# Rebalancing of the two fast block multiplications of the feed-forward part: how operand sums are formed, which PSUM banks the early products use, and when vector work is issued

A Trainium2 kernel in Tile, reviewed for correctness before it was run.

## The reference

~~~python
import math
import jax, jax.numpy as jnp
from jax import lax
import numpy as np
D_MODEL = 2048
BATCH = 1
SEQ = 512
DEPTH = 1
CHUNK = 64
LEFT_CHUNKS = 8
BAND = LEFT_CHUNKS + 1
MIX_WIDTH = D_MODEL
ATTN_WIDTH = MIX_WIDTH // 2
POOL_WIDTH = MIX_WIDTH - ATTN_WIDTH
HEAD_DIM = 128
N_HEADS = ATTN_WIDTH // HEAD_DIM
REL_CLIP = 128
POOL_WINDOWS = (2, 4, 8, 16)
N_POOL_GROUPS = len(POOL_WINDOWS)
POOL_GROUP = POOL_WIDTH // N_POOL_GROUPS
IN_WIDTH = 3 * ATTN_WIDTH + POOL_WIDTH
D_FF = 5632
CONV_WIDTH = 3
NORM_EPS = 1e-6
kernel_name = "hybrid_chunked_attn_multiscale_pool_convffn"
def rms_norm(x, g):
    xf = x.astype(jnp.float32)
    y = xf * lax.rsqrt(jnp.mean(xf * xf, axis=-1, keepdims=True) + NORM_EPS)
    return (y * g.astype(jnp.float32)).astype(x.dtype)
def _band_bias_index():
    q_pos = np.arange(CHUNK) + LEFT_CHUNKS * CHUNK
    k_pos = np.arange(BAND * CHUNK)
    rel = np.clip(q_pos[:, None] - k_pos[None, :], -REL_CLIP, REL_CLIP)
    return (rel + REL_CLIP).astype(np.int32)
def chunked_attention(q, k, v, rel_bias):
    B, S, H, Dh = q.shape
    N = S // CHUNK
    qc = q.reshape(B, N, CHUNK, H, Dh)
    pad = ((0, 0), (LEFT_CHUNKS * CHUNK, 0), (0, 0), (0, 0))
    kc = jnp.pad(k, pad).reshape(B, N + LEFT_CHUNKS, CHUNK, H, Dh)
    vc = jnp.pad(v, pad).reshape(B, N + LEFT_CHUNKS, CHUNK, H, Dh)
    scale = 1.0 / math.sqrt(Dh)
    scores = jnp.concatenate(
        [jnp.einsum('bnqhd,bnkhd->bnhqk', qc, kc[:, j:j + N],
                    preferred_element_type=jnp.float32) for j in range(BAND)],
        axis=-1) * scale
    bias = rel_bias.astype(jnp.float32)[:, _band_bias_index()]
    scores = scores + bias[None, None]
    key_chunk = np.repeat(np.arange(BAND), CHUNK)
    valid = (jnp.arange(N)[:, None] + key_chunk[None, :]) >= LEFT_CHUNKS
    scores = jnp.where(valid[None, :, None, None, :], scores, jnp.float32(-1e30))
    probs = jax.nn.softmax(scores, axis=-1).astype(v.dtype)
    out = 0.0
    for j in range(BAND):
        out = out + jnp.einsum('bnhqk,bnkhd->bnqhd',
                               probs[..., j * CHUNK:(j + 1) * CHUNK], vc[:, j:j + N])
    return out.reshape(B, S, H, Dh)
def multiscale_pool(u, pool_w, pool_scale):
    B, S, _ = u.shape
    uf = u.astype(jnp.float32)
    cs = jnp.cumsum(uf, axis=1)
    pos_count = jnp.arange(1, S + 1, dtype=jnp.float32)
    groups = []
    for g, w in enumerate(POOL_WINDOWS):
        sl = slice(g * POOL_GROUP, (g + 1) * POOL_GROUP)
        csg = cs[..., sl]
        shifted = jnp.pad(csg, ((0, 0), (w, 0), (0, 0)))[:, :S]
        count = jnp.minimum(pos_count, jnp.float32(w))[None, :, None]
        groups.append((csg - shifted) / count - uf[..., sl])
    pooled = jnp.stack(groups, axis=2).astype(u.dtype)
    mixed = jnp.einsum('bsgc,gcd->bsgd', pooled, pool_w).reshape(B, S, POOL_WIDTH)
    return mixed * pool_scale
def causal_dwconv(u, conv_w, conv_b):
    S = u.shape[1]
    up = jnp.pad(u, ((0, 0), (CONV_WIDTH - 1, 0), (0, 0)))
    out = conv_b
    for t in range(CONV_WIDTH):
        out = out + up[:, t:t + S] * conv_w[t]
    return out
def setup_inputs(seed: int = 0) -> dict:
    key = jax.random.key(seed)
    ks = jax.random.split(key, 16)
    f32 = jnp.float32
    nrm = lambda k, shape, s: jax.random.normal(k, shape, f32) * s
    gain = lambda k, n: 1.0 + 0.02 * jax.random.normal(k, (DEPTH, n), f32)
    return {
        "x": nrm(ks[0], (BATCH, SEQ, D_MODEL), 1.0),
        "pre_mix_g": gain(ks[1], D_MODEL),
        "w_in": nrm(ks[2], (DEPTH, D_MODEL, IN_WIDTH), D_MODEL ** -0.5),
        "rel_bias": nrm(ks[3], (DEPTH, N_HEADS, 2 * REL_CLIP + 1), 0.1),
        "pool_w": nrm(ks[4], (DEPTH, N_POOL_GROUPS, POOL_GROUP, POOL_GROUP), POOL_GROUP ** -0.5),
        "pool_scale": gain(ks[5], POOL_WIDTH),
        "w_o": nrm(ks[6], (DEPTH, MIX_WIDTH, D_MODEL), MIX_WIDTH ** -0.5),
        "post_mix_g": gain(ks[7], D_MODEL),
        "pre_ffn_g": gain(ks[8], D_MODEL),
        "w_up": nrm(ks[9], (DEPTH, D_MODEL, 2 * D_FF), D_MODEL ** -0.5),
        "conv_w": nrm(ks[10], (DEPTH, CONV_WIDTH, 2 * D_FF), CONV_WIDTH ** -0.5),
        "conv_b": nrm(ks[11], (DEPTH, 2 * D_FF), 0.01),
        "w_down": nrm(ks[12], (DEPTH, D_FF, D_MODEL), D_FF ** -0.5),
        "post_ffn_g": gain(ks[13], D_MODEL),
    }
def reference(x, pre_mix_g, w_in, rel_bias, pool_w, pool_scale, w_o, post_mix_g,
              pre_ffn_g, w_up, conv_w, conv_b, w_down, post_ffn_g):
    B, S, _ = x.shape
    for l in range(DEPTH):
        h = rms_norm(x, pre_mix_g[l])
        z = h @ w_in[l]
        q = z[..., :ATTN_WIDTH].reshape(B, S, N_HEADS, HEAD_DIM)
        k = z[..., ATTN_WIDTH:2 * ATTN_WIDTH].reshape(B, S, N_HEADS, HEAD_DIM)
        v = z[..., 2 * ATTN_WIDTH:3 * ATTN_WIDTH].reshape(B, S, N_HEADS, HEAD_DIM)
        u = z[..., 3 * ATTN_WIDTH:]
        a = chunked_attention(q, k, v, rel_bias[l]).reshape(B, S, ATTN_WIDTH)
        p = multiscale_pool(u, pool_w[l], pool_scale[l])
        m = jnp.concatenate([a, p], axis=-1) @ w_o[l]
        x = x + rms_norm(m, post_mix_g[l])
        h = rms_norm(x, pre_ffn_g[l])
        up = causal_dwconv(h @ w_up[l], conv_w[l], conv_b[l])
        y = (jax.nn.gelu(up[..., :D_FF], approximate=True) * up[..., D_FF:]) @ w_down[l]
        x = x + rms_norm(y, post_ffn_g[l])
    return x
_drawn_inputs = setup_inputs
def setup_inputs(seed=0):
    import zlib
    import numpy as np
    out = dict(_drawn_inputs(seed))
    spreads = {}
    factors = {'pre_mix_g': 3.249,
     'rel_bias': 5.425,
     'pool_scale': 3.342,
     'post_mix_g': 3.428,
     'pre_ffn_g': 3.434,
     'conv_b': 6.831,
     'post_ffn_g': 4.813}
    for name, (base, spread) in spreads.items():
        noise = np.random.default_rng([zlib.crc32(name.encode()), seed]).standard_normal(out[name].shape)
        drawn = base * np.exp(spread * noise) if base else spread * noise
        out[name] = __import__('jax').numpy.asarray(drawn.astype(out[name].dtype))
    for name, factor in factors.items():
        out[name] = (out[name] * factor).astype(out[name].dtype)
    return out
~~~

## The kernel before

This version passed the check below.

Parts that the change does not touch are left out, as marked.

~~~python
import math
from contextlib import ExitStack
import concourse.bass as bass
import concourse.tile as tile
from concourse import mybir
from concourse._compat import with_exitstack
from concourse.masks import make_identity
F32 = mybir.dt.float32
F32R = mybir.dt.float32r
AF = mybir.ActivationFunctionType
ALU = mybir.AluOpType
AX = mybir.AxisListType
P = 128
S = 512
D = 2048
NT = S // P
KD = D // P
CHUNK = 64
HEADS = 8
DH = 128
ATTN = HEADS * DH
WINDOWS = (2, 4, 8, 16)
F = 5632
KF = F // P
EPS = 1e-6
WARM = 9
NU = KF // 2
EARLY = 5
PAIRED = EARLY - 1
CU = 4
AHEAD = 3
T = S // 2
SCALE = 1.0 / math.sqrt(DH)
PAD = 16
V_PREMIX = 0
V_POSTMIX = V_PREMIX + KD
V_PREFFN = V_POSTMIX + KD
V_PSCALE = V_PREFFN + KD
V_CONV = V_PSCALE + 8
V_ALL = V_CONV + 4 * 2 * KF
# ... lines 41 to 44 left out
class Weights:
    def __init__(self, specs, load, ahead):
        self.specs, self.load, self.ahead, self.tiles, self.used = specs, load, ahead, [], 0
    def prefetch(self, n=None):
        upto = min(len(self.specs), self.used + (self.ahead if n is None else n))
        while len(self.tiles) < upto:
            self.tiles.append(self.load(*self.specs[len(self.tiles)]))
    def get(self, name, ahead=None):
        assert self.specs[self.used][0] == name, (self.specs[self.used][0], name)
        self.used += 1
# ... lines 55 to 59 left out
def encoder_layer(ctx: ExitStack, tc: tile.TileContext, x, xT, vecs, rel, post_mix, post_ffn,
# ... lines 61 to 63 left out
    const = ctx.enter_context(tc.tile_pool(name="const", bufs=1))
    phase = ctx.enter_context(ExitStack())
    big = phase.enter_context(tc.tile_pool(name="big", bufs=1))
    mixing = ctx.enter_context(ExitStack())
    acc = mixing.enter_context(tc.tile_pool(name="acc", bufs=1))
    psum = ctx.enter_context(tc.tile_pool(name="psum", bufs=1, space=bass.MemoryType.PSUM))
    singles = ctx.enter_context(ExitStack())
    def upper(name, stack):
        return stack.enter_context(tc.tile_pool(name=name, bufs=1, space=bass.MemoryType.PSUM, reuse_waits="tile"))
    upper_pool = upper("psb", singles)
    dram = ctx.enter_context(tc.tile_pool(name="dram", bufs=1, space=bass.MemoryType.DRAM))
    cycle = list(range(8))
    def bank(name, at=None):
# ... lines 77 to 80 left out
        return pool.tile([P, 512], F32, tag=f"ps{at}", bufs=1, name=name)
    def acc8(name, which, dt=F32):
        return acc.tile([P, 2048], dt, tag="acc" + which, bufs=2, name=name)
    def raw4(name):
        return big.tile([P, 1024], F32, tag="raw", bufs=6, name=name)
    def w4(name):
        return big.tile([P, 1024], F32R, tag="w4", bufs=8, name=name)
    vec = const.tile([P, V_ALL], F32, name="vec")
    nc.sync.dma_start(vec[:, :V_CONV], vecs[:, :V_CONV])
    ident = const.tile([P, P], F32, name="ident")
    make_identity(nc, ident)
    ones = const.tile([P, 1], F32, name="ones")
    nc.vector.memset(ones, 1.0)
    early = const.tile([P, P], F32, name="early")
    nc.vector.memset(early, 0.0)
    table = const.tile([P, 1], F32, name="table")
    nc.scalar.activation(table, ones, AF.Copy)
    mhalf = const.tile([P, NT], F32, name="mhalf")
# ... lines 99 to 102 left out
    def col(v, i):
        return vec[:, v + i:v + i + 1]
    def split(hi, lo, src, scale=None):
        if scale is None:
            rounded = nc.scalar.activation(hi, src, AF.Copy)
# ... lines 108 to 112 left out
        return rounded.ins
    def load_w(name, src, a, b, ring=w4):
        n = a * b
        raw, hi, lo = raw4(name + "r"), ring(name + "h"), ring(name + "l")
        load_w.last = nc.sync.dma_start(raw[:, :n].rearrange("p (a b) -> p a b", a=a), src).ins
        split(hi[:, :n], lo[:, :n], raw[:, :n])
        return tuple(v[:, :n].rearrange("p (a b) -> p a b", a=a) for v in (hi, lo))
    def mm3(ps, l, r, first, last):
        nc.tensor.matmul(ps, l[0], r[0], start=first, stop=False)
        nc.tensor.matmul(ps, l[0], r[1], start=False, stop=False)
        nc.tensor.matmul(ps, l[1], r[0], start=False, stop=last)
    def whole(name):
        return big.tile([P, 8 * S], F32R, tag="hT", bufs=4, name=name)
    def hT4(name, shape):
        return whole(name).rearrange("p (s a b) -> p s a b", s=2, a=shape)
    def factor8(v, a):
        return v.rearrange("p (a s b) -> p s a b", s=2, a=a)
    def blk(hT, kb, sl=slice(None)):
        return tuple(hT[kb // 4][:, part, kb % 4, sl] for part in range(2))
    def part(w, *idx):
# ... lines 133 to 166 left out
    wo_sum = {i: dram.tile([ATTN, ATTN], F32, name=f"wo_sum{i}") for i in (5, 7, 6, 3)}
    wo_factor = {1: wo_quarter(0, 0), 2: wo_quarter(0, 1), 4: wo_quarter(1, 1), **wo_sum}
    WO_ORDER = 1, 2, 6, 7, 4, 5, 3
# ... lines 170 to 173 left out
    def wo_sums():
        def piece(src, r):
            return src[r * 256:(r + 1) * 256, :]
        steps = [(5, wo_quarter(1, 1), 0), (7, wo_quarter(0, 0), 0), (5, wo_quarter(1, 0), 1), (7, wo_quarter(1, 0), 1),
# ... lines 178 to 189 left out
    R = const.tile([P, S], F32, name="R")
    rt = const.tile([P, NT], F32, name="rt")
    const.tile([P, 40], F32, name="place")
# ... lines 193 to 221 left out
    with tc.tile_pool(name="p1", bufs=2, reuse_waits="tile") as p1:
        def t512(tag, dt=F32, bufs=2):
            return p1.tile([P, S], dt, tag=tag, bufs=bufs, name=tag)
# ... lines 225 to 234 left out
        recip = p1.tile([P, len(WINDOWS), PAD], F32, name="recip", bufs=1)
# ... lines 236 to 239 left out
        pth = p1.tile([P, 1408], F32R, tag="pth", bufs=1, name="pth")
        ptl = p1.tile([P, 1408], F32R, tag="ptl", bufs=1, name="ptl")
        PT_AT, PT_Q = (0, 512, 896, 1152), (0, P, 2 * P, 2 * P)
# ... lines 243 to 287 left out
        def scores(h):
# ... lines 289 to 295 left out
            for t in range(NT):
# ... lines 297 to 301 left out
                nm = p1.tile([P, 1], F32, tag="st", bufs=16, name="nm")
                nc.vector.tensor_reduce(nm, s[:, :n], axis=AX.X, op=ALU.max, negate=True)
                sm = p1.tile([P, 1], F32, tag="st", bufs=16, name="sm")
                nc.scalar.activation(s[:, :n], s[:, :n], AF.Exp, bias=nm, accum_out=sm)
                rs = p1.tile([P, 1], F32, tag="st", bufs=16, name="rs")
# ... lines 307 to 331 left out
        def pool_keep(g, j, ps):
            w = WINDOWS[g]
            u = p1.tile([P, PAD + S], F32, tag="u", bufs=2, name="u")
# ... lines 335 to 337 left out
            while step < w:
                nxt = p1.tile([P, PAD + S], F32, tag="us", bufs=2, name="us")
# ... lines 340 to 343 left out
            edge = p1.tile([P, PAD], F32, tag="uf", bufs=2, name="uf")
# ... lines 345 to 411 left out
        GROUPS = (0, 4), (4, 2), (6, 2)
# ... lines 413 to 430 left out
        def mf(i, k0, n, v):
            put(wo_f[i], k0, n, v)
        def at(f, kb, sl=slice(None)):
            return tuple(f[kb // 4][:, half, kb % 4, sl] for half in range(2))
        def second(k0, n):
# ... lines 436 to 472 left out
        X = new_banks("mx", 0)
# ... lines 474 to 481 left out
    NC = (NU - 2) // CU
    H, C = S // 2, D // 2
    gd = [[dram.tile([P, CU, 2, H], F32, name=f"gd{c}_{i}") for i in range(2)] for c in range(NC)]
    gd_last = [dram.tile([P, 2, S], F32, name=f"gd{u}") for u in (NU - 2, NU - 1)]
    sums = {n: dram.tile([2 * P, C], F32, name=f"sum{n}") for n in ("11", "16", "53", "74", "57")}
    ctx.enter_context(tc.tile_pool(name="edge", bufs=1, side="right")).tile([P, 56], F32, name="edge")
    pr = ctx.enter_context(tc.tile_pool(name="pr", bufs=2, side="right", reuse_waits="tile"))
    ps_ = phase.enter_context(tc.tile_pool(name="side", bufs=1, side="right", reuse_waits="tile"))
    later, turns = {}, {}
    def side(name):
        return ps_.tile([P, S], F32, tag="side", bufs=1, name=name)
    def right_tile(tag, name, dt=F32R):
        n = turns[tag] = turns.get(tag, -1) + 1
        if later and n % (2 + LATER[tag]) >= 2:
            return later[tag](name, dt)
        return pr.tile([P, CU, S], dt, tag=tag, bufs=2, name=name)
    LATER = {"raw1": 1, "wh": 2, "wl": 1}
    def raw1(name, dt=F32):
        return right_tile("raw1", name, dt)
    def in_turn(dest, src):
        with tc.issue_after(in_turn.last):
            in_turn.last = nc.sync.dma_start(dest, src).ins
        return in_turn.last
    in_turn.last = load_w.last
    def w_block(j, l, c=0, cs=slice(0, C)):
        r = 256 * CU * c
        return w_down[r:r + 256 * CU, l * C + cs.start:l * C + cs.stop].rearrange(
            "(u j p) n -> p u j n", j=2, p=P)[:, :, j, :]
    wd_sum = {i: dram.tile([P, CU, C], F32, name=f"wd_sum{i}") for i in (5, 7, 6, 4)}
    def wd_sums():
        for n, src, add in ((5, w_block(0, 0), 0), (7, w_block(0, 1), 0), (5, w_block(0, 1), 1), (7, w_block(1, 1), 1),
                            (6, wd_sum[5], 0), (6, w_block(1, 1), 1), (4, wd_sum[6], 0), (4, w_block(1, 0), 1)):
            for u in range(CU):
                if add:
                    with tc.issue_after(factors.last_add):
                        nc.gpsimd.dma_start(wd_sum[n][:, u, :], src[:, u, :], accum_op=ALU.add)
                else:
                    with tc.issue_after(factors.last_load):
                        nc.sync.dma_start(wd_sum[n][:, u, :], src[:, u, :])
                yield
    def right(c, cc):
        cs = slice(cc * S, (cc + 1) * S)
        def load(j, l, ring=None):
            b = (ring or (later["raw2"] if j else raw1))(f"b{j}{l}")
            (nc.sync.dma_start if c > 1 else in_turn)(b, w_block(j, l, c, cs))
            return b
        def first_chunk(i):
            if i in (1, 2):
                return ahead.pop((cc, i), None) or load(i - 1, 0, raw1)
            b = (raw1 if i in (7, 3) else later["raw2"])(f"b{i}")
            in_turn(b, w_block(1, 1, c, cs) if i == 3 else wd_sum[i][:, :, cs])
            return b
        b = {}
        order = yield
        while True:
            i = order
            if i < 0 and c:
                b[11] = load(0, 0)
            elif i < 0:
                ahead[cc, -i] = first_chunk(-i)
            if i < 0:
                order = yield
                continue
            if c == 0:
                v = first_chunk(i)
            else:
                for jl in {1: (11, 12), 5: (11, 12), 7: (22,), 6: (22,), 3: (22,), 2: (21,), 4: (21,)}[i]:
                    if jl not in b:
                        b[jl] = load(jl // 10 - 1, jl % 10 - 1)
                for n, into, other in ((5, 11, 12), (7, 12, 22), (6, 11, 22), (4, 21, 11)):
                    if i == n:
                        nc.vector.tensor_add(b[into], b[into], b[other])
                v = b[{1: 11, 5: 11, 7: 12, 6: 11, 2: 21, 3: 22, 4: 21}[i]]
            if not later and len(firsts) < 2:
                pair = whole("b").rearrange("p (s u n) -> p s u n", s=2, u=CU)
                hi, lo = pair[:, 0], pair[:, 1]
            else:
                hi, lo = right_tile("wh", "bh"), right_tile("wl", "bl")
            split(hi, lo, v)
            order = yield hi, lo
    ORDER, LAST_ORDER = (1, 5, 7, 6, 2, 3, 4), (1, 2, 5, 7, 6, 3, 4)
# ... lines 563 to 565 left out
    DEST = {1: "16", 5: "57", 7: "57", 6: "16", 2: "11", 3: "53", 4: "74"}
    ADDED = {2: 1, 3: 5, 4: 7}
    kept, begun, ahead = {}, set(), {}
    def multiply(l, r):
        ps = [bank(f"p{t}") for t in range(2)]
        for u in range(CU):
            for t in range(2):
# ... lines 573 to 593 left out
    x2d = [dram.tile([P, D], F32, name=f"x2d{t}") for t in range(2, NT)]
    def hold(tag, name, dt=F32R):
        return pr.tile([P, CU, S], dt, tag=tag, bufs=2, name=name)
# ... lines 597 to 600 left out
    class Factors:
        AHEAD, LOOK = 4, 6
        def __init__(self):
# ... lines 604 to 607 left out
            for k in range(EARLY - 1, n):
                late = [(k - 1, 6), (k - 1, 3)]
                if k < EARLY:
                    o = [(k, 4), (k, 5), (k + 1, 4), (k, 7)]
                elif k == n - 1:
                    o = [(k, 4), (k, 1), (k, 5), (k, 2), *late, (k, 6), (k, 7)]
                else:
                    o = [(k, 4), (k, 1), (k, 2), *late, (k, 5), (k, 7)][k == EARLY:]
                self.order += o
            self.order += [(n - 1, 3)]
            self.last = n - 1
            self.alone = *range(EARLY), n - 1
            self.raw, self.made, self.loaded, self.used = {}, [], 0, 0
            self.held = {"x": [], "r": []}
            self.homes = []
        def block(self, k, m, kh):
            return w_up[k // 2, k % 2, m, kh]
        def source(self, k, i):
            if i == 1:
                return "y"
            if i == 2:
                return "z"
            if i == 7:
                return "v" if k < EARLY else "y"
            if i in (6, 3) and k in (2, 3):
                return "v"
            return "w" if i == 4 and k in self.alone else "x"
        LOADS = {"x": (1, 1), "w": (1, 1), "y": (0, 0), "z": (0, 1), "v": (1, 0), "u": (0, 1)}
        def ahead(self, k, v):
            self.raw[k, "x"] = v
            nc.sync.dma_start(v, self.block(k, 1, 1))
            self.add(k, "x", 1, 0)
        def load(self, k, i):
            what = "u" if i == 3 and k in (1, 2, 3, 4) else self.source(k, i)
            if (k, what) in self.raw:
                return True
            in_x = what == "x" and k >= 2 or what == "w" and k == self.last
            held, n = (self.held["x"], 3) if in_x else (self.held["r"], 6)
            if len(held) >= n and held[-n] in self.raw:
                return False
            if in_x and p3 is None:
                return False
            held.append((k, what))
            v = raw_x("wx") if in_x else raw4("w" + what)
            self.last_load = in_turn(v, self.block(k, *self.LOADS[what]))
            self.raw[k, what] = v
            if what == "x" and k in self.alone:
                self.add(k, "x", 1, 0)
            if what == "v":
                self.add(k, "v", 0, 0)
            return True
        def add(self, k, what, m, kh):
            self.last_add = nc.gpsimd.dma_start(self.raw[k, what], self.block(k, m, kh), accum_op=ALU.add).ins
        def make(self, k, i):
            early, what = k < EARLY, self.source(k, i)
            v = self.raw[k, what]
            if i == 6 and k in (2, 3):
                nc.vector.tensor_add(v, v, self.raw.pop((k, "w")))
            if i == 3 and k:
                nc.vector.tensor_add(v, v, self.raw.pop((k, "u" if early else "z")))
            hi, lo = self.homes.pop(0) if self.homes else (w4("wfh"), w4("wfl"))
            split(hi, lo, v)
            if i == 4 and k not in self.alone:
                self.add(k, "x", 1, 0)
            elif i == 1 and not early:
                self.add(k, "y", 1, 0)
            elif i == 5 and k not in (2, 3):
                self.add(k, "x", 0, 0)
            elif i == 6 and not k:
                self.add(k, "x", 0, 1)
            elif not (i == 6 or i == 2 and not early or i in (4, 7) and k in (2, 3)):
                del self.raw[k, what]
            self.made.append(tuple(v.rearrange("p (a b) -> p a b", a=8) for v in (hi, lo)))
        def prefetch(self, n):
            upto = self.used + n + max(0, 2 - self.used)
            while n > 0 and len(self.made) < min(len(self.order), upto):
                self.look(upto + self.LOOK)
                self.make(*self.order[len(self.made)])
            if n > 0:
                self.look(upto + self.LOOK)
        def begin(self, homes):
            self.homes = homes
            while self.homes:
                self.look(len(self.made) + 1)
                self.make(*self.order[len(self.made)])
        def look(self, upto):
            while self.loaded < min(len(self.order), upto) and self.load(*self.order[self.loaded]):
                self.loaded += 1
        def get(self, n=AHEAD):
            self.used += 1
            self.prefetch(0)
            self.prefetch(n)
            v, self.made[self.used - 1] = self.made[self.used - 1], None
            return v
    def flat(v):
        return v.rearrange("p a b -> p (a b)")
    p3, factors = None, Factors()
    banks, gates, zs, t57, pairs = {}, {}, {}, {}, None
    end = factors.last
    def raw_x(name):
        return p3.tile([P, 1024], F32, tag="x", bufs=3, name=name)
    HOMES = {(0, "12"): 4, (1, "12"): 5, (2, "12"): 6, (3, "12"): 7, (4, "12"): 3,
             (0, "57"): 0, (1, "57"): 1, (2, "57"): 0, (3, "57"): 2,
             (0, "6"): 2, (1, "6"): 4, (2, "6"): 4,
             (0, "34"): 2, (1, "34"): 0, (2, "34"): 5, (3, "34"): 1}
    def half_bank(k, i):
        tag = {5: "57", 7: "57", 1: "12", 2: "12", 6: "6", 3: "34", 4: "34"}[i]
        if (k, i) == (3, 6):
            return banks[2, "6"][0], slice(T, S)
        if (k, tag) not in banks:
            banks[k, tag] = bank(f"q{tag}_{k}", HOMES[k, tag]),
        return banks[k, tag][0], slice(T, S) if i in (7, 2, 4) else slice(0, T)
    def pair_bank(k, i):
        tag = "57" if i in (5, 7) else "34"
        if (k, tag) not in banks:
            n = 2 if tag == "57" else k % 2
            banks[k, tag] = pairs.tile([P, 2, S], F32, tag=f"pair{n}", bufs=1, name=f"q{tag}_{k}")
        return banks[k, tag][:, int(i in (7, 4)), :]
    def begin_z(k):
        z = zs[k] = flat(new_z())
        q12 = banks.pop((k, "12"))[0]
        nc.scalar.activation(z[:, 3 * T:], q12[:, :T], AF.Copy)
        nc.vector.tensor_add(z[:, :T], q12[:, T:], z[:, 3 * T:])
    def begin_one(k):
        z, q1 = flat(new_z()), banks.pop((k, "1"))
        zs[k] = z
        nc.scalar.activation(z[:, 3 * T:], q1[:, :T], AF.Copy)
        nc.vector.tensor_add(z[:, 3 * T:], q1[:, T:], z[:, 3 * T:])
    def begin_two(k):
        z, q2 = zs[k], banks.pop((k, "2"))
        nc.vector.tensor_add(z[:, :T], q2[:, :T], z[:, 3 * T:])
        nc.vector.tensor_add(z[:, :T], q2[:, T:], z[:, :T])
    def keep_pair(k):
        q57 = banks.pop((k, "57"))
        t57[k] = v = side("t57").rearrange("p (a b) -> p a b", a=2)
        copied = nc.scalar.activation(v, q57[:, :, :T], AF.Copy).ins
        return copied, nc.vector.tensor_add(v, q57[:, :, T:], v).ins
    def finish_six(k):
        z, q6, t = zs[k], banks.pop((k, "6")), t57.pop(k)
        v2 = z[:, 3 * T:]
        for half in range(2):
# ... lines 749 to 752 left out
    def done_bank(k, tag):
        return banks.pop((k, tag))[0]
    def begin_first():
        a, b = zs[0] = R, side("z0")
        q12 = done_bank(0, "12")
        nc.scalar.activation(b[:, T:], q12[:, :T], AF.Copy)
        nc.vector.tensor_add(a[:, :T], q12[:, T:], b[:, T:])
    def keep_first():
        a, b = zs[0]
        q6, q57 = done_bank(0, "6"), done_bank(0, "57")
        nc.vector.tensor_add(b[:, T:], q6[:, :T], b[:, T:])
        nc.vector.tensor_add(a[:, T:], q57[:, :T], b[:, T:])
        nc.vector.tensor_add(b[:, :T], q57[:, T:], b[:, T:])
        nc.vector.tensor_add(b[:, T:], q57[:, :T], b[:, :T])
    def keep_six(k):
        if k not in zs:
            begin_z(k)
        z = zs[k]
        if k == 3:
            q6 = done_bank(2, "6")[:, T:]
        elif k == 2:
            q6 = banks[2, "6"][0]
        else:
            q6 = done_bank(k, "6")
        q57, v2 = done_bank(k, "57"), z[:, 3 * T:]
        nc.vector.tensor_add(v2, q6[:, :T], v2)
        nc.vector.tensor_add(z[:, T:3 * T].rearrange("p (a b) -> p a b", a=2),
                             q57.rearrange("p (a b) -> p a b", a=2),
                             v2[:, None, :].to_broadcast([P, 2, T]))
        nc.vector.tensor_add(v2, q57[:, :T], z[:, 2 * T:3 * T])
    def both(f, kb):
        return f[kb // 4][:, :, kb % 4, :]
    def seven(k, i):
        w = factors.get(Factors.AHEAD - {(end - 1, 5): 1, (end - 1, 7): 2}.get((k, i), 0))
        if k < PAIRED or k == PAIRED and i < 3:
            ps, half = half_bank(k, i)
            for kb in range(8):
                mm3(ps[:, half], part(w, kb), at(h_f[i], kb), kb == 0, kb == 7)
            return
        if i in (1, 2, 6):
            ps = banks[k, str(i)] = bank(f"q{i}_{k}", int(i == 2))
        else:
            ps = pair_bank(k, i)
# ... lines 796 to 812 left out
    with tc.tile_pool(name="p2", bufs=1, reuse_waits="tile") as p2:
        ssq = p2.tile([P, NT, 4], F32, name="ssq")
        ssq2 = p2.tile([P, NT, 2], F32, name="ssq2")
        rms = [[p2.tile([P, 1], F32, name=f"r{n}{t}") for t in range(NT)] for n in "mx"]
# ... lines 817 to 856 left out
        def load_x(t):
            xs = hold_rows("wl", f"x{t}")
            for j in range(2):
                nc.sync.dma_start(xs[j], x[(2 * t + j) * P:(2 * t + j + 1) * P, :])
            return xs
        def norm(t, j, xs, engines):
            v, r = m[2 * t + j], rms[0][2 * t + j]
            rstd2(r, ssq[:, 2 * t + j, :])
            for c in range(2):
                cs = slice(c * C, (c + 1) * C)
                nc.vector.scalar_tensor_tensor(v[:, cs], v[:, cs], r, xs[j][:, cs], op0=ALU.mult, op1=ALU.add)
                nc.scalar.activation(xs[j][:, cs], v[:, cs], AF.Square, accum_out=ssq2[:, 2 * t + j, c:c + 1])
            r = rms[1][2 * t + j]
            rstd2(r, ssq2[:, 2 * t + j, :])
            xn = hold("wh", f"xn{t}{j}", F32).rearrange("p a b -> p (a b)")
            for c in range(2):
                cs = slice(c * C, (c + 1) * C)
                if engines[c] == "A":
                    nc.scalar.activation(xn[:, cs], v[:, cs], AF.Copy, scale=r)
                else:
                    nc.vector.tensor_scalar_mul(xn[:, cs], v[:, cs], r)
            nc.sync.dma_start(x2d[j] if t else out[j * P:(j + 1) * P, :], v)
            return xn
        def turned(t, xn, first):
            h = [acc8(f"h{k}{t}", "AB"[t]).rearrange("p (a b) -> p a b", a=8) for k in range(2)]
            for q in range(8):
                ps = bank(f"xt{t}_{q}", first + q % (3 if t else 4))
                for i in range(2):
                    for j in range(2):
                        at_ = i * T + j * P
                        nc.tensor.transpose(ps[:, at_:at_ + P], xn[j][:, (2 * q + i) * P:(2 * q + i + 1) * P], ident)
                for i in range(2):
                    kb = 2 * q + i
                    nc.scalar.activation(h[kb // 8][:, kb % 8, :], ps[:, i * T:(i + 1) * T], AF.Copy,
                                         scale=col(V_PREFFN, kb))
                if t == 0 and q % 2:
# ... lines 893 to 897 left out
        for n, first_bank in ((2, 4), (6, 0), (7, 4), (4, 0)):
            B = new_banks(f"m{n}", first_bank)
# ... lines 900 to 903 left out
            if n == 7:
                xs = load_x(0)
                early_x = hold("raw1", "wx", F32).rearrange("p (j a) b -> p j (a b)", j=2)
                for k in range(2):
                    factors.ahead(k, early_x[:, k, :])
        xn = [norm(0, j, xs, "AA") for j in range(2)]
        xs = load_x(1)
        gT = [[eight(f"gT0{k}") for k in range(2)], None]
        turning = turned(0, xn, 4)
        for n in (5, 3):
            B = new_banks(f"m{n}", 4 if n == 5 else 0)
            for cc in range(2):
                late = (lambda q: h0.append(next(turning))) if n == 3 else None
                h0, ps = [], [B[cc, t] for t in range(2)]
                if (n, cc) == (3, 0):
                    late_h = whole("gT10")
                    homes = late_h.rearrange("p (i s n) -> p i s n", i=2, s=2)
                    factors.begin([(homes[:, i, 0, :], homes[:, i, 1, :]) for i in range(2)])
                if (n, cc) == (3, 1):
                    xn = []
                    def after(t):
                        mixed(3, 1, t, ps[t])
                        xn.append(norm(1, t, xs, "AA"))
                    wo_last(ps, late, after)
                    continue
                wo_product(n, cc, ps, late)
                for t in range(2):
                    mixed(n, cc, t, ps[t])
        gT[1] = [eight("gT10", late_h), eight("gT11")]
        h_f = {1: gT[0][0], 2: gT[0][1], 5: gT[1][0], 3: gT[1][1]}
        turning = turned(1, xn, 0)
        for k, i in factors.order[:2 * EARLY]:
            seven(k, i)
            if (k, i) == (1, 1):
                begin_first()
            for _ in range({(3, 1): 2, (3, 2): 3, (4, 1): 3}.get((k, i), 0)):
                h1 = next(turning)
        h0 = h0[-1]
        for i, tag in ((7, "wl"), (6, "wh"), (4, "raw1")):
            h_f[i] = hold_factor(tag, f"h{i}")
        def pieces(op):
            return [op(*(h[k][:, k0:k0 + 4, :] for k in range(2) for h in (h0, h1))) for k0 in (0, 4)]
        def combine(i, op):
            for k0, v in zip((0, 4), pieces(op)):
                put(h_f[i], k0, 4, v)
        def minus(a, b, out):
            nc.vector.tensor_sub(out, a, b)
            return out
        def minus_sum(a, b, out):
            nc.vector.scalar_tensor_tensor(out, a, -1.0, b, op0=ALU.mult, op1=ALU.subtract)
            return out
        rest = iter(factors.order[2 * EARLY:])
        combine(5, lambda b11, b12, b21, b22: minus(b11, b12, b11))
        combine(7, lambda b11, b12, b21, b22: minus(b22, b12, b12))
        seven(*next(rest))
        combine(6, lambda b11, b12, b21, b22: minus_sum(b11, b22, b11))
        pieces(lambda b11, b12, b21, b22: minus_sum(b11, b21, b21))
        seven(*next(rest))
        combine(3, lambda b11, b12, b21, b22: b22)
        seven(*next(rest))
        seven(*next(rest))
        keep_first()
        combine(4, lambda b11, b12, b21, b22: b21)
    mixing.close()
    p3 = phase.enter_context(tc.tile_pool(name="p3", bufs=2, reuse_waits="tile"))
    def taps(z, b, c):
        v = [col(V_CONV, 4 * b + i) for i in range(4)]
        nc.scalar.activation(c, z, AF.Identity, scale=v[2], bias=v[3])
        nc.vector.scalar_tensor_tensor(c[:, 1:], z[:, :S - 1], v[1], c[:, 1:], op0=ALU.mult, op1=ALU.add)
        nc.vector.scalar_tensor_tensor(c[:, 2:], z[:, :S - 2], v[0], c[:, 2:], op0=ALU.mult, op1=ALU.add)
    def new_z():
        return p3.tile([P, 2, S], F32, tag="z", name="z")
    def gate(u, z):
        a = p3.tile([P, 2, S], F32, tag="ca", name="ca")
# ... lines 978 to 981 left out
    def product(u, g, z):
        for j in range(2):
            c = p3.tile([P, S], F32, tag="cb", name="cb")
            taps(z[j], KF + 2 * u + j, c)
            nc.vector.tensor_mul(g[:, j, :], g[:, j, :], c)
        if u < NC * CU:
            for i in range(2):
                nc.gpsimd.dma_start(gd[u // CU][i][:, u % CU, :, :], g[:, :, i * H:(i + 1) * H])
        else:
            nc.gpsimd.dma_start(gd_last[u - NC * CU], g)
    def rows_of(z):
        return z if isinstance(z, tuple) else (z[:, :S], z[:, S:])
    def keep_all(k):
        z = zs.pop(k)
        if k == 0:
            q34 = done_bank(k, "34")
            for v, half in ((z[0][:, T:], slice(0, T)), (z[1][:, :T], slice(T, S))):
                nc.vector.tensor_add(v, q34[:, half], v)
        elif k < PAIRED:
            nc.vector.tensor_add(z[:, T:3 * T], done_bank(k, "34"), z[:, T:3 * T])
        else:
            q34, v = banks.pop((k, "34")), z[:, T:3 * T].rearrange("p (a b) -> p a b", a=2)
            for half in range(2):
                nc.vector.tensor_add(v, q34[:, :, half * T:(half + 1) * T], v)
        u = k // 2
        if k == end:
            with tc.issue_after(split.low):
                product(u, gates.pop(u), rows_of(z))
        elif k % 2:
            product(u, gates.pop(u), rows_of(z))
        else:
            gates[u] = gate(u, rows_of(z))
    def first_left():
        def load(i, j):
            v = raw4(f"a{i}{j}").rearrange("p (u n) -> p u n", u=CU)
            in_turn(v, gd[0][i][:, :, j, :])
            return v
        def parts(v):
            hi, lo = (w4(f"a{p}").rearrange("p (u n) -> p u n", u=CU) for p in "hl")
            split(hi, lo, v)
            return hi, lo
        for j in range(2):
            yield parts(load(0, j))
    for _ in range(2):
        new_z()
    for _ in range(2):
        p3.tile([P, 2, S], F32, tag="ca", name="ca")
# ... lines 1029 to 1033 left out
    def next_first():
        cc, i = ORDER0[len(firsts)]
        r = rights[cc].send(i)
        firsts.append((cc, i, firsts[i - 1][2] if cc else next(lefts), r))
    up_banks, done = ctx.enter_context(ExitStack()), {}
    summing = wd_sums()
    for k, i in rest:
        if k == PAIRED and pairs is None:
            begin_z(k)
            singles.close()
            pairs = up_banks.enter_context(
                tc.tile_pool(name="pairs", bufs=1, space=bass.MemoryType.PSUM, reuse_waits="tile"))
            for n in (1, 2, 0):
                pairs.tile([P, 2, S], F32, tag=f"pair{n}", bufs=1, name="place")
        seven(k, i)
        if k > PAIRED and i == 1:
            begin_one(k)
        if k > PAIRED and i == 2:
            begin_two(k)
        done.setdefault(k, set()).add(i)
        if i == 1 and k > EARLY:
            next(summing, None)
        if k >= PAIRED and i in (5, 7) and {5, 7} <= done[k]:
            copied, added = keep_pair(k)
            if k == end - 1:
                with tc.issue_after(copied), tc.issue_after(added):
                    factors.prefetch(Factors.AHEAD)
        if (k, i) == (end, 7):
            finish_six(k)
            next_first()
        if (k, i) == (end, 4):
            for n in (1, 2):
                rights[0].send(-n)
        if (k, i) in ((end, 2), (end - 1, 3)):
            with tc.issue_after(split.last), tc.issue_after(split.low):
                next_first()
        if (k, i) == (end - 1, 3):
            for n in (1, 2):
                rights[1].send(-n)
# ... lines 1073 to 1096 left out
    with tc.tile_pool(name="p4", bufs=2, reuse_waits="tile") as p4:
        def ring(tag, shape, n):
            return lambda name, dt=F32: p4.tile([P, *shape], dt, tag=tag, bufs=n, name=name)
# ... lines 1100 to 1108 left out
        def left(c):
            def load(i):
                g = half_g(f"gc{i}")
                (nc.sync.dma_start if c > 1 else in_turn)(g, gd[c][i])
# ... lines 1113 to 1119 left out
            while True:
# ... lines 1121 to 1130 left out
                hi, lo = slot_h("ah", F32R), slot_l("al", F32R)
                split(hi, lo, v[i])
                i = yield hi, lo
        def factors():
            nonlocal right_split
            for c in range(NC):
                ls, made = left(c), {}
                rs = rights
                if c:
                    rs = [right(c, cc) for cc in range(2)]
                    for r in rs:
                        next(r)
                if c == 1:
                    rs[0].send(-1)
                if c:
                    next(ls)
                for cc, i in [(cc, i) for cc in range(2) for i in order_of(c, cc)] if c else ORDER0[4:]:
                    r = rs[cc].send(i)
                    right_split = split.last
                    if (c, cc, i) == (0, 0, 5):
                        next(ls)
                    if i not in made:
                        made[i] = ls.send(i)
                    yield c, cc, i, made[i], r
        ready, right_split = [], None
        def next_product():
            c, cc, i, l, r = ready.pop(0)
            keep_product(c, cc, i, multiply(l, r))
        def keep_first_of(n):
            for _ in range(n):
                with tc.issue_after(right_split or split.last), tc.issue_after(split.last), tc.issue_after(split.low):
                    keep_product(0, *firsts.pop(0))
        keep_first_of(2)
        for f in factors():
# ... lines 1165 to 1209 left out
        def piece(tag, bufs, n=S):
            return p4.tile([P, n], F32, tag=tag, bufs=bufs, name=tag)
        parts, scaled, ssqs, befores = [[] for _ in range(NT)], [[] for _ in range(NT)], {}, {}
        def last(t, cols):
            ps = bank(f"yl{t}")[:, :cols.stop - cols.start]
            for i in range(2):
# ... lines 1216 to 1281 left out
def kernel(x, pre_mix_g, w_in, rel_bias, pool_w, pool_scale, w_o, post_mix_g,
# ... lines 1283 to 1305 left out
    for name, a in ins.items():
        a = np.ascontiguousarray(a)
        arrays[f"in_{name}"] = a
        aps.append(nc.dram_tensor(f"in_{name}", a.shape, mybir.dt.from_np(a.dtype), kind="ExternalInput").ap())
    out = nc.dram_tensor("out_0", (S, D), F32, kind="ExternalOutput").ap()
# ... lines 1311 to 1315 left out
~~~

## The change

The change moves summing work between DMA and VectorE and smooths the hand-over from the early half-bank products to the paired ones. The DRAM sums of `w_down` now cover only the first column half of chunk 0, and the second half forms its sums in SBUF as later chunks already do. The last `w_up` block builds factors 6 and 3 from `w` and the finished `y`, so it no longer waits for another accumulating DMA. Bank 1 and bank 3 swap roles so that product (4,"12") survives the closing of the upper PSUM pool, the gate of block 2 is deferred, and some factor splits are queued behind PSUM evacuation.

~~~diff
--- before.py
+++ after.py
@@ -506,19 +506,21 @@
     def w_block(j, l, c=0, cs=slice(0, C)):
         r = 256 * CU * c
         return w_down[r:r + 256 * CU, l * C + cs.start:l * C + cs.stop].rearrange(
             "(u j p) n -> p u j n", j=2, p=P)[:, :, j, :]
-    wd_sum = {i: dram.tile([P, CU, C], F32, name=f"wd_sum{i}") for i in (5, 7, 6, 4)}
+    wd_sum = {i: dram.tile([P, CU, S], F32, name=f"wd_sum{i}") for i in (5, 7, 6, 4)}
     def wd_sums():
-        for n, src, add in ((5, w_block(0, 0), 0), (7, w_block(0, 1), 0), (5, w_block(0, 1), 1), (7, w_block(1, 1), 1),
-                            (6, wd_sum[5], 0), (6, w_block(1, 1), 1), (4, wd_sum[6], 0), (4, w_block(1, 0), 1)):
-            for u in range(CU):
+        def block(j, l):
+            return w_block(j, l, 0, slice(0, S))
+        for n, src, add in ((5, block(0, 0), 0), (7, block(0, 1), 0), (5, block(0, 1), 1), (7, block(1, 1), 1),
+                            (6, wd_sum[5], 0), (6, block(1, 1), 1), (4, wd_sum[6], 0), (4, block(1, 0), 1)):
+            for u in range(0, CU, 2):
                 if add:
                     with tc.issue_after(factors.last_add):
-                        nc.gpsimd.dma_start(wd_sum[n][:, u, :], src[:, u, :], accum_op=ALU.add)
+                        nc.gpsimd.dma_start(wd_sum[n][:, u:u + 2, :], src[:, u:u + 2, :], accum_op=ALU.add)
                 else:
                     with tc.issue_after(factors.last_load):
-                        nc.sync.dma_start(wd_sum[n][:, u, :], src[:, u, :])
+                        nc.sync.dma_start(wd_sum[n][:, u:u + 2, :], src[:, u:u + 2, :])
                 yield
     def right(c, cc):
         cs = slice(cc * S, (cc + 1) * S)
         def load(j, l, ring=None):
@@ -526,29 +528,29 @@
             (nc.sync.dma_start if c > 1 else in_turn)(b, w_block(j, l, c, cs))
             return b
         def first_chunk(i):
             if i in (1, 2):
-                return ahead.pop((cc, i), None) or load(i - 1, 0, raw1)
-            b = (raw1 if i in (7, 3) else later["raw2"])(f"b{i}")
-            in_turn(b, w_block(1, 1, c, cs) if i == 3 else wd_sum[i][:, :, cs])
+                return ahead.pop(i, None) or load(i - 1, 0, raw1)
+            b = later["raw1" if i in (7, 3) else "raw2"](f"b{i}")
+            in_turn(b, w_block(1, 1, c, cs) if i == 3 else wd_sum[i])
             return b
         b = {}
         order = yield
         while True:
             i = order
-            if i < 0 and c:
-                b[11] = load(0, 0)
-            elif i < 0:
-                ahead[cc, -i] = first_chunk(-i)
             if i < 0:
+                if c or cc:
+                    b[{1: 11, 2: 21}[-i]] = load(-i - 1, 0, raw1)
+                else:
+                    ahead[-i] = first_chunk(-i)
                 order = yield
                 continue
-            if c == 0:
+            if c == cc == 0:
                 v = first_chunk(i)
             else:
-                for jl in {1: (11, 12), 5: (11, 12), 7: (22,), 6: (22,), 3: (22,), 2: (21,), 4: (21,)}[i]:
+                for jl in {1: (11, 12)[:1 + (c > 0)], 5: (11, 12), 7: (22,), 6: (22,), 3: (22,), 2: (21,), 4: (21,)}[i]:
                     if jl not in b:
-                        b[jl] = load(jl // 10 - 1, jl % 10 - 1)
+                        b[jl] = load(jl // 10 - 1, jl % 10 - 1, later["raw1"] if (c, cc, jl) == (0, 1, 12) else None)
                 for n, into, other in ((5, 11, 12), (7, 12, 22), (6, 11, 22), (4, 21, 11)):
                     if i == n:
                         nc.vector.tensor_add(b[into], b[into], b[other])
                 v = b[{1: 11, 5: 11, 7: 12, 6: 11, 2: 21, 3: 22, 4: 21}[i]]
@@ -628,10 +630,10 @@
             if i == 2:
                 return "z"
             if i == 7:
                 return "v" if k < EARLY else "y"
-            if i in (6, 3) and k in (2, 3):
-                return "v"
+            if i in (6, 3) and k in (2, 3, self.last):
+                return "v" if k < EARLY else "w"
             return "w" if i == 4 and k in self.alone else "x"
         LOADS = {"x": (1, 1), "w": (1, 1), "y": (0, 0), "z": (0, 1), "v": (1, 0), "u": (0, 1)}
         def ahead(self, k, v):
             self.raw[k, "x"] = v
@@ -660,23 +662,23 @@
             self.last_add = nc.gpsimd.dma_start(self.raw[k, what], self.block(k, m, kh), accum_op=ALU.add).ins
         def make(self, k, i):
             early, what = k < EARLY, self.source(k, i)
             v = self.raw[k, what]
-            if i == 6 and k in (2, 3):
-                nc.vector.tensor_add(v, v, self.raw.pop((k, "w")))
+            if i == 6 and k in (2, 3, self.last):
+                nc.vector.tensor_add(v, v, self.raw.pop((k, "w")) if early else self.raw[k, "y"])
             if i == 3 and k:
                 nc.vector.tensor_add(v, v, self.raw.pop((k, "u" if early else "z")))
             hi, lo = self.homes.pop(0) if self.homes else (w4("wfh"), w4("wfl"))
             split(hi, lo, v)
             if i == 4 and k not in self.alone:
                 self.add(k, "x", 1, 0)
             elif i == 1 and not early:
                 self.add(k, "y", 1, 0)
-            elif i == 5 and k not in (2, 3):
+            elif i == 5 and k not in (2, 3, self.last):
                 self.add(k, "x", 0, 0)
             elif i == 6 and not k:
                 self.add(k, "x", 0, 1)
-            elif not (i == 6 or i == 2 and not early or i in (4, 7) and k in (2, 3)):
+            elif not (i == 6 or i == 2 and not early or i in (4, 7) and k in (2, 3) or i == 4 and k == self.last):
                 del self.raw[k, what]
             self.made.append(tuple(v.rearrange("p (a b) -> p a b", a=8) for v in (hi, lo)))
         def prefetch(self, n):
             upto = self.used + n + max(0, 2 - self.used)
@@ -705,12 +707,12 @@
     banks, gates, zs, t57, pairs = {}, {}, {}, {}, None
     end = factors.last
     def raw_x(name):
         return p3.tile([P, 1024], F32, tag="x", bufs=3, name=name)
-    HOMES = {(0, "12"): 4, (1, "12"): 5, (2, "12"): 6, (3, "12"): 7, (4, "12"): 3,
-             (0, "57"): 0, (1, "57"): 1, (2, "57"): 0, (3, "57"): 2,
+    HOMES = {(0, "12"): 4, (1, "12"): 5, (2, "12"): 6, (3, "12"): 7, (4, "12"): 1,
+             (0, "57"): 0, (1, "57"): 3, (2, "57"): 0, (3, "57"): 2,
              (0, "6"): 2, (1, "6"): 4, (2, "6"): 4,
-             (0, "34"): 2, (1, "34"): 0, (2, "34"): 5, (3, "34"): 1}
+             (0, "34"): 2, (1, "34"): 0, (2, "34"): 5, (3, "34"): 3}
     def half_bank(k, i):
         tag = {5: "57", 7: "57", 1: "12", 2: "12", 6: "6", 3: "34", 4: "34"}[i]
         if (k, i) == (3, 6):
             return banks[2, "6"][0], slice(T, S)
@@ -730,10 +732,10 @@
         nc.vector.tensor_add(z[:, :T], q12[:, T:], z[:, 3 * T:])
     def begin_one(k):
         z, q1 = flat(new_z()), banks.pop((k, "1"))
         zs[k] = z
-        nc.scalar.activation(z[:, 3 * T:], q1[:, :T], AF.Copy)
-        nc.vector.tensor_add(z[:, 3 * T:], q1[:, T:], z[:, 3 * T:])
+        begin_one.copied = nc.scalar.activation(z[:, 3 * T:], q1[:, :T], AF.Copy).ins
+        begin_one.added = nc.vector.tensor_add(z[:, 3 * T:], q1[:, T:], z[:, 3 * T:]).ins
     def begin_two(k):
         z, q2 = zs[k], banks.pop((k, "2"))
         nc.vector.tensor_add(z[:, :T], q2[:, :T], z[:, 3 * T:])
         nc.vector.tensor_add(z[:, :T], q2[:, T:], z[:, :T])
@@ -762,9 +764,9 @@
         q6, q57 = done_bank(0, "6"), done_bank(0, "57")
         nc.vector.tensor_add(b[:, T:], q6[:, :T], b[:, T:])
         nc.vector.tensor_add(a[:, T:], q57[:, :T], b[:, T:])
         nc.vector.tensor_add(b[:, :T], q57[:, T:], b[:, T:])
-        nc.vector.tensor_add(b[:, T:], q57[:, :T], b[:, :T])
+        return nc.vector.tensor_add(b[:, T:], q57[:, :T], b[:, :T]).ins
     def keep_six(k):
         if k not in zs:
             begin_z(k)
         z = zs[k]
@@ -782,9 +784,9 @@
         nc.vector.tensor_add(v2, q57[:, :T], z[:, 2 * T:3 * T])
     def both(f, kb):
         return f[kb // 4][:, :, kb % 4, :]
     def seven(k, i):
-        w = factors.get(Factors.AHEAD - {(end - 1, 5): 1, (end - 1, 7): 2}.get((k, i), 0))
+        w = factors.get(Factors.AHEAD - {(PAIRED, 7): 1, (EARLY, 1): 2, (end - 1, 5): 1, (end - 1, 7): 2}.get((k, i), 0))
         if k < PAIRED or k == PAIRED and i < 3:
             ps, half = half_bank(k, i)
             for kb in range(8):
                 mm3(ps[:, half], part(w, kb), at(h_f[i], kb), kb == 0, kb == 7)
@@ -876,12 +878,12 @@
                 else:
                     nc.vector.tensor_scalar_mul(xn[:, cs], v[:, cs], r)
             nc.sync.dma_start(x2d[j] if t else out[j * P:(j + 1) * P, :], v)
             return xn
-        def turned(t, xn, first):
+        def turned(t, xn, homes):
             h = [acc8(f"h{k}{t}", "AB"[t]).rearrange("p (a b) -> p a b", a=8) for k in range(2)]
             for q in range(8):
-                ps = bank(f"xt{t}_{q}", first + q % (3 if t else 4))
+                ps = bank(f"xt{t}_{q}", homes[q % len(homes)])
                 for i in range(2):
                     for j in range(2):
                         at_ = i * T + j * P
                         nc.tensor.transpose(ps[:, at_:at_ + P], xn[j][:, (2 * q + i) * P:(2 * q + i + 1) * P], ident)
@@ -908,9 +910,9 @@
                     factors.ahead(k, early_x[:, k, :])
         xn = [norm(0, j, xs, "AA") for j in range(2)]
         xs = load_x(1)
         gT = [[eight(f"gT0{k}") for k in range(2)], None]
-        turning = turned(0, xn, 4)
+        turning = turned(0, xn, (4, 5, 6, 7))
         for n in (5, 3):
             B = new_banks(f"m{n}", 4 if n == 5 else 0)
             for cc in range(2):
                 late = (lambda q: h0.append(next(turning))) if n == 3 else None
@@ -930,9 +932,9 @@
                 for t in range(2):
                     mixed(n, cc, t, ps[t])
         gT[1] = [eight("gT10", late_h), eight("gT11")]
         h_f = {1: gT[0][0], 2: gT[0][1], 5: gT[1][0], 3: gT[1][1]}
-        turning = turned(1, xn, 0)
+        turning = turned(1, xn, (0, 2, 3))
         for k, i in factors.order[:2 * EARLY]:
             seven(k, i)
             if (k, i) == (1, 1):
                 begin_first()
@@ -956,15 +958,16 @@
         combine(5, lambda b11, b12, b21, b22: minus(b11, b12, b11))
         combine(7, lambda b11, b12, b21, b22: minus(b22, b12, b12))
         seven(*next(rest))
         combine(6, lambda b11, b12, b21, b22: minus_sum(b11, b22, b11))
-        pieces(lambda b11, b12, b21, b22: minus_sum(b11, b21, b21))
+        with tc.issue_after(split.low):
+            pieces(lambda b11, b12, b21, b22: minus_sum(b11, b21, b21))
         seven(*next(rest))
         combine(3, lambda b11, b12, b21, b22: b22)
         seven(*next(rest))
         seven(*next(rest))
-        keep_first()
-        combine(4, lambda b11, b12, b21, b22: b21)
+        with tc.issue_after(keep_first()):
+            combine(4, lambda b11, b12, b21, b22: b21)
     mixing.close()
     p3 = phase.enter_context(tc.tile_pool(name="p3", bufs=2, reuse_waits="tile"))
     def taps(z, b, c):
         v = [col(V_CONV, 4 * b + i) for i in range(4)]
@@ -1002,9 +1005,15 @@
         else:
             q34, v = banks.pop((k, "34")), z[:, T:3 * T].rearrange("p (a b) -> p a b", a=2)
             for half in range(2):
                 nc.vector.tensor_add(v, q34[:, :, half * T:(half + 1) * T], v)
+        if k == 2:
+            zs["kept"] = z
+            return
         u = k // 2
+        if k == 3:
+            gates[u] = gate(u, rows_of(zs.pop("kept")))
+            begin_z(PAIRED)
         if k == end:
             with tc.issue_after(split.low):
                 product(u, gates.pop(u), rows_of(z))
         elif k % 2:
@@ -1038,17 +1047,19 @@
     up_banks, done = ctx.enter_context(ExitStack()), {}
     summing = wd_sums()
     for k, i in rest:
         if k == PAIRED and pairs is None:
-            begin_z(k)
             singles.close()
             pairs = up_banks.enter_context(
                 tc.tile_pool(name="pairs", bufs=1, space=bass.MemoryType.PSUM, reuse_waits="tile"))
             for n in (1, 2, 0):
                 pairs.tile([P, 2, S], F32, tag=f"pair{n}", bufs=1, name="place")
         seven(k, i)
         if k > PAIRED and i == 1:
             begin_one(k)
+            if k == EARLY:
+                with tc.issue_after(begin_one.copied), tc.issue_after(begin_one.added):
+                    factors.prefetch(Factors.AHEAD - 1)
         if k > PAIRED and i == 2:
             begin_two(k)
         done.setdefault(k, set()).add(i)
         if i == 1 and k > EARLY:
@@ -1140,8 +1151,9 @@
                     rs = [right(c, cc) for cc in range(2)]
                     for r in rs:
                         next(r)
                 if c == 1:
+                    turns["raw1"] += 1
                     rs[0].send(-1)
                 if c:
                     next(ls)
                 for cc, i in [(cc, i) for cc in range(2) for i in order_of(c, cc)] if c else ORDER0[4:]:
~~~

## The check

The check is the build for the chip, then a run in the instruction-level simulator with its race detector on. The run must end, and the outputs must be finite and agree with the reference within bounds. The ways it can end:

A. it passes
B. a data race: two accesses to the same memory (SBUF, PSUM or DRAM) that nothing orders, a PSUM bank conflict among them
C. a semaphore race: a wait that different increments can meet, or an increment or clear that is not ordered with a wait and can change what the wait sees
D. deadlock or hang: instructions wait on each other for ever, whether the build finds the cycle, the simulator stops, or the run times out
E. NaN or inf turns up in an output or on the way
F. wrong values: finite, but they differ from the reference by more than the check allows
G. a read of memory that was never written or still holds another tile's data, or an access out of bounds
H. the build refuses the kernel: no space, an operand or instruction that the hardware rules do not allow, or a check of the builder such as low-precision accumulation
I. the chip stops the program with an error

## The review, before the run

**Right operand of chunk 0 (the riskiest area).**
- For `cc == 1`, the sends of -1 and -2 store `b[11]` and `b[21]` in `pr` "raw1". Both now live until i=4.
- The single-buffer ring was checked taking `later["raw1"]` as one slot, as `LATER["raw1"] = 1` suggests. It receives b7, b3, then b12 of the second half, then b11 of chunk 1. Each one's last reader precedes the next in code if `ORDER0[4:]` runs all of cc=0 before cc=1.
- An interleaved order would break this. b7 would wait for b12, b12 would need b22, and b22 is queued behind b7 by `in_turn`. `ORDER0` is not shown. The alternation raw2, raw1, raw2, raw1, raw2 over 5, 7, 6, 3, 4 and the cc-major order of later chunks both fit the safe form. This place deserves the least trust.
- The in-place chain is 11+=12, 12+=22, 11+=22, 21+=11. It gives the same sums as `wd_sum` 5, 7, 6, 4. Both `ORDER` and `LAST_ORDER` without 1 and 2 leave 5, 7, 6, 3, 4, which suits the chain.

**Ring phase.** The old code reached chunk 1 with n=8. The new code has n=3 after the four early loads, `turns["raw1"] += 1` makes it 4, and the next load is n=5. Both are 2 modulo 3, so chunk 1's b11 goes to `later` and the phases afterwards match the old ones. Its b12 (n=6) waits for the second half's i=4, which lies earlier in code.

**`wd_sum`.** The tile is [P, 4, 512]. Steps u=0 and 2 cover it fully. The generator yields 16 times, and `i == 1 and k > EARLY` gives 38 calls, so it finishes around k=21. The only reader outside `wd_sums` itself is cc=0, columns 0 to 511. DMA accumulation stays on GpSimd, as the Trainium skill's "DMA: Bandwidth & Descriptors" requires.

**Last `w_up` block (k=43).**
- Order: 4, 1, 5, 2, (42,6), (42,3), 6, 7, 3.
- `w`=(1,1) is kept after 4. `y` becomes (0,0)+(1,0) after 1. Factor 6 is w+y, the former three-term sum. Factor 7 reads `y` unchanged and deletes it. Factor 3 adds `z` and deletes `w`. `x` is deleted after 5.
- Held "x" tiles are 42x, 43w and 43x, which is three for three buffers. The lookups for 6 and 3 find `w` still in `raw`.

**PSUM banks.**
- The early region is a consistent swap of 1 and 3. The transposes use 0, 2, 3 and (4,"12") uses 1. Bank 3 then serves (1,"57") and (3,"34").
- All eight steps of `turned`, four transposes each, are issued by (4,1), before (1,"57").
- `begin_z(PAIRED)` empties bank 1 before (5,2) takes it.
- (3,"34") now appears to sit in the upper pool, so `keep_all(3)` is best placed before `singles.close()`. The shown loop puts every k=3 product before (4,4). The call to `keep_all` itself is hidden.
- Same-bank accesses stay ordered by Tile, so the collision described in the skill's "PSUM — Partial Sum Buffer" is not newly exposed.

**`z` ring, two buffers.** `zs["kept"]` holds z2 until `gate` in `keep_all(3)`. `begin_z(4)` follows that gate and takes its slot while z3 is still live. `product` then frees z3 before `begin_one(5)`. At most two are live once z1 is gone.

**Prefetch counts.** Let p be the index of (4,7). It makes up to p+3, (5,1) adds nothing, the explicit prefetch makes p+4, and (5,2) resumes at p+6. Every factor exists before its `get`, and raw loads only move later.

**`issue_after`.** Every new edge points to an earlier instruction: `split.low`, the result of `keep_first()`, `begin_one.copied` and `begin_one.added`. None of those depends on the work it delays.

**Shapes and numerics.** `turned` gets a tuple at both calls. `ahead` is now keyed by i alone and used only for cc=0. The fp32 sums change only in order. No new SBUF tile is allocated.

Chances: A 0.74, B 0.03, C 0.01, D 0.10, E 0.01, F 0.05, G 0.02, H 0.03, I 0.01.

Forecast: A

## The result

The version passed the check.

## An earlier try

An earlier version of this change deadlocked:

~~~text
DeadlockException: Deadlock detected!
Tile b7_13153 (needed by I-13154, InstDMACopy from kernel.py::503) is waiting for a slot of tag 'raw1' of pool 'pr' (bufs=2); all of that tag's slots are held by b00_12905, b10_12907.
If the tiles on a line above must be live at the same time, raise bufs= for their tag or give some of them another tag.
  line 1322, in kernel: with tile.TileContext(nc) as tc:
~~~

From that version to this one:

~~~diff
--- before.py
+++ after.py
@@ -524,38 +524,38 @@
     def right(c, cc):
         cs = slice(cc * S, (cc + 1) * S)
         def load(j, l, ring=None):
             b = (ring or (later["raw2"] if j else raw1))(f"b{j}{l}")
             (nc.sync.dma_start if c > 1 else in_turn)(b, w_block(j, l, c, cs))
             return b
         def first_chunk(i):
             if i in (1, 2):
                 return ahead.pop(i, None) or load(i - 1, 0, raw1)
-            b = (raw1 if i in (7, 3) else later["raw2"])(f"b{i}")
+            b = later["raw1" if i in (7, 3) else "raw2"](f"b{i}")
             in_turn(b, w_block(1, 1, c, cs) if i == 3 else wd_sum[i])
             return b
         b = {}
         order = yield
         while True:
             i = order
             if i < 0:
                 if c or cc:
                     b[{1: 11, 2: 21}[-i]] = load(-i - 1, 0, raw1)
                 else:
                     ahead[-i] = first_chunk(-i)
                 order = yield
                 continue
             if c == cc == 0:
                 v = first_chunk(i)
             else:
                 for jl in {1: (11, 12)[:1 + (c > 0)], 5: (11, 12), 7: (22,), 6: (22,), 3: (22,), 2: (21,), 4: (21,)}[i]:
                     if jl not in b:
-                        b[jl] = load(jl // 10 - 1, jl % 10 - 1)
+                        b[jl] = load(jl // 10 - 1, jl % 10 - 1, later["raw1"] if (c, cc, jl) == (0, 1, 12) else None)
                 for n, into, other in ((5, 11, 12), (7, 12, 22), (6, 11, 22), (4, 21, 11)):
                     if i == n:
                         nc.vector.tensor_add(b[into], b[into], b[other])
                 v = b[{1: 11, 5: 11, 7: 12, 6: 11, 2: 21, 3: 22, 4: 21}[i]]
             if not later and len(firsts) < 2:
                 pair = whole("b").rearrange("p (s u n) -> p s u n", s=2, u=CU)
                 hi, lo = pair[:, 0], pair[:, 1]
             else:
                 hi, lo = right_tile("wh", "bh"), right_tile("wl", "bl")
@@ -1146,18 +1146,19 @@
             nonlocal right_split
             for c in range(NC):
                 ls, made = left(c), {}
                 rs = rights
                 if c:
                     rs = [right(c, cc) for cc in range(2)]
                     for r in rs:
                         next(r)
                 if c == 1:
+                    turns["raw1"] += 1
                     rs[0].send(-1)
                 if c:
                     next(ls)
                 for cc, i in [(cc, i) for cc in range(2) for i in order_of(c, cc)] if c else ORDER0[4:]:
                     r = rs[cc].send(i)
                     right_split = split.last
                     if (c, cc, i) == (0, 0, 5):
                         next(ls)
                     if i not in made:
~~~

## Which parts matter

Each of these was run through the same check:

- the change without its part at lines 510 to 550 (from `wd_sum = {i: dram.tile([P, CU, C], F32, name=f"wd_sum{i}") for i in (5`) of the kernel before: passed the check
- the change without its part at lines 632 to 674 (from `if i in (6, 3) and k in (2, 3):`) of the kernel before: passed the check

## Why

**What the earlier try decides.** The riskiest place is the "raw1" ring of pool `pr`, which has two buffers.
- In the second half of chunk 0 (`cc == 1`), the sends of -1 and -2 store `b[11]` and `b[21]` there. Both stay live until the second half's factor 4, whose in-place sum `(4, 21, 11)` reads both.
- `right_tile` counts n=0 and 1 for the first half's two early loads and n=2 and 3 for the second half's. In the earlier try, `(raw1 if i in (7, 3) else later["raw2"])(f"b{i}")` made the first half's b7 n=4.
- With `LATER["raw1"]` equal to 1, 4 % 3 = 1 sent b7 to `pr`. Both slots there were held by the tiles the message names, `b00` and `b10`.

**Code order of that deadlock.** The two holders are loaded first, at `(end - 1, 3)`. The waiter b7 comes next. The holders' remaining readers, in the second half's factors 5, 6 and 4, come after it.
- b7 waits for a slot that only those readers can free.
- The first of them needs `b[12]`. Its DMA goes through `in_turn`, behind b7's, and, with the first half's b3 at n=5, it would have drawn n=6 (6 % 3 = 0) from the same `pr` tag, also behind b7.
- That the holders are the second half's tiles is inferred: the first half's pair is read only by its own splits.

**What holds now.** `b = later["raw1" if i in (7, 3) else "raw2"](f"b{i}")` and the exception for `(c, cc, jl) == (0, 1, 12)` keep b7, b3 and b12 out of `pr`. Nothing in the lines shown that is queued before the second half's sums then needs the two held slots.
- If `later["raw1"]` has one slot, b7, b3, b12 and chunk 1's b11 pass through it in turn. Each one's last reader precedes the next in code, provided `ORDER0[4:]` lists the first half first.
- `turns["raw1"] += 1` makes chunk 1's first load n=5. Like the old n=8, that is 2 modulo 3 and goes to `later`.

**Sums.** 5 = 11+12, 7 = 12+22, 6 = 5+22 and 4 = 6+21 equal the `wd_sum` recipes. They need 5 before 7 and 6, and 6 before 4, which both orders give. `if c == cc == 0:` keeps the second half away from `wd_sum`, which now has only S columns. If `cc == 1` still took that branch, it would multiply the first half's columns in factors 5, 7, 6 and 4 (not run).

**Last `w_up` block.** Factor 6 is `w` plus the finished `y`. Factor 7 reads `y` unchanged, and factor 3 adds `z` to the changed `w`. `or i == 4 and k == self.last` keeps `w` alive.

**PSUM and the z ring.** (4,"12") now sits in bank 1, which (5,2) takes next. `begin_z(PAIRED)` in `keep_all(3)` must read it first. Calling the gate of the kept tile before `begin_z` frees a slot of the two-buffer "z" tag. This rests on reading the code alone.

**The part runs.** The change passes without the `w_down` part and also without the last-block part, so nothing else in it needs either one to pass the check. In the first of those runs the extra turn stayed in, so chunk 1 began at n=9 and went to `pr`. A shifted phase is therefore not fatal by itself in that layout.

**Not settled.** The three edits since the earlier try were never separated. The size of `later["raw1"]`, the text of `ORDER0` and the call to `keep_all` lie in lines left out. The bank swap, the prefetch limits and the `issue_after` blocks were not run apart.

## On a chip

The pass does not show whether the moved sums and the delayed splits save time on a chip; no timing is shown. The DRAM sums also rest on each accumulating DMA waiting until the earlier DMA that wrote the same bytes has completed, because the Trainium skill's "DMA: Bandwidth & Descriptors" says an accumulate beside another access of the same bytes can lose a write on trn2. Those waits are generated when the kernel is built, and no chip run is shown.

## The review in hindsight

The forecast was right, and the section on the right operand of chunk 0 decided it. The review saw that `b[11]` and `b[21]` "now live until i=4". It checked that in the `later["raw1"]` ring "Each one's last reader precedes the next in code", and it worked out the phase (n=5 against the old n=8). It also put its least trust where the earlier try deadlocked, and deadlock had its largest chance after a pass.

There is one real gap. The review imagined the break as an interleaved order and did not ask what the explicit `later["raw1"]` protects against. Counting b7 through `right_tile` gives n=4 and 4 % 3 = 1. That is the `pr` ring, where both long-lived tiles sit, so a request that `right_tile` sends to `pr` before the second half's factor 4 is the danger. The condition about `ORDER0` was stated openly and lies in lines left out.

## What to carry to other kernels

When a change makes a tile live longer, recount every later request to its tag up to its new last reader, including requests that arrive through a helper that alternates rings. If as many tiles as the tag has buffers are held, and a request that precedes their last readers in code falls on that tag, look for a load those readers need queued behind the request. Diverting those requests to another ring removes the wait on this tag, but the other ring's holders and readers must then be checked in the same way, and the helper's turn number recounted.
